# A change to a kernel

A Trainium2 kernel in raw Bass. Each change is traced through the code before it is run; then its result is given, and at the end why.

## The inputs

From the reference program:

~~~python
D_MODEL = 1024
BATCH = 1
SEQ = 256
DEPTH = 2
GRID_W = 64
CTX_LEN = 256
N_EVEN = (DEPTH + 1) // 2
N_ODD = DEPTH // 2
D_FF = 4 * D_MODEL
NORM_EPS = 1e-6
NEG_INF = -1e30
FNET_GROUPS = 8
FNET_GROUP_W = 64
FNET_W = FNET_GROUPS * FNET_GROUP_W
SSD_HEAD_DIM = 64
SSD_HEADS = 24
SSD_GROUPS = 4
SSD_HPG = SSD_HEADS // SSD_GROUPS
SSD_STATE = 128
SSD_INNER = SSD_HEADS * SSD_HEAD_DIM
SSD_CONV_DIM = SSD_INNER + 2 * SSD_GROUPS * SSD_STATE
SSD_CONV_W = 5
SSD_CHUNK = 128
EVEN_IN = FNET_W + SSD_INNER + SSD_CONV_DIM + 2 * SSD_HEADS
EVEN_MIX = FNET_W + SSD_INNER
HEAD_DIM = 64
WIN_Q_HEADS = 8
WIN_KV_HEADS = 2
WIN_GQA = WIN_Q_HEADS // WIN_KV_HEADS
WIN_RADIUS = 128
WIN_BLOCK = 128
NA_HEADS = 8
NA_ROWS = 8
NA_COLS = 16
ODD_IN = (WIN_Q_HEADS + 2 * WIN_KV_HEADS) * HEAD_DIM + 3 * NA_HEADS * HEAD_DIM
ODD_MIX = (WIN_Q_HEADS + NA_HEADS) * HEAD_DIM
ROPE_THETA = 10000.0
kernel_name = "hybrid_fourier_ssd_window_na_prefix_trunk"
~~~

The reference program's inputs, by name, type and shape:

~~~text
x: float32 [1, 256, 1024]
c: float32 [1, 1024]
ctx: float32 [1, 256, 1024]
c_ctx: float32 [1024]
w_mod: float32 [2, 1024, 6144]
b_mod: float32 [2, 6144]
norm_mix_g: float32 [2, 1024]
norm_ff_g: float32 [2, 1024]
w_ff1: float32 [2, 1024, 4096]
w_ff2: float32 [2, 4096, 1024]
w_in_even: float32 [1, 1024, 4656]
conv_w: float32 [1, 5, 2560]
conv_b: float32 [1, 2560]
dt_bias: float32 [1, 2, 24]
a_log: float32 [1, 2, 24]
d_skip: float32 [1, 24]
ssd_norm_g: float32 [1, 1536]
w_out_even: float32 [1, 2048, 1024]
w_in_odd: float32 [1, 1024, 2304]
q_norm_win: float32 [1, 64]
k_norm_win: float32 [1, 64]
sink_win: float32 [1, 8]
q_norm_na: float32 [1, 64]
k_norm_na: float32 [1, 64]
rpb_na: float32 [1, 8, 15, 31]
w_out_odd: float32 [1, 1024, 1024]
~~~

## The kernel

This version passes the check below. Parts that the changes do not touch are left out, as marked.

~~~python
import math
from contextlib import ExitStack
import concourse.bass as bass
from concourse import mybir
import numpy as np
ALU = mybir.AluOpType
ACT = mybir.ActivationFunctionType
AX = mybir.AxisListType.X
F32 = mybir.dt.float32
F32R = mybir.dt.float32r
P = 128
D = 1024
SEQ = 256
CTX = 256
T = SEQ + CTX
NCH = T // P
KT = D // P
NMOD = 6 * KT
D_FF = 4 * D
EPS = 1e-6
NEG = -1e30
GRID_W = 64
FN_W = 512
FN_T = FN_W // P
G = 4
R = 6
HD = 64
GX = R * HD
XT = GX // P
NS = 128
NH = G * R
INNER = NH * HD
COL_Z = FN_W
COL_X = COL_Z + INNER
COL_B = COL_X + INNER
COL_C = COL_B + G * NS
COL_DT = COL_C + G * NS
CONV_T = (INNER + 2 * G * NS) // P
CONV_W = 5
PADW = SEQ + CONV_W - 1
RING = 4
BASE = 16512
AHEAD = 2
LEAD = 3
FF_CHUNKS = D_FF // D
QUADS = 4
# ... lines 47 to 51 left out
MRH = 2 * MR0
HT = KT // 2
# ... lines 54 to 56 left out
MOD_WITH = (0, 1, 2, 4, 5, 7, 9, 11, 13, 14)
MOD_AFTER = (0, 2, 4, 5, 7, 8, 10, 11)
MOD_ROW, MOD_COL, MOD_ADD = 14, 15, 15
B_GEMM = (0, 1)
B_TR = 2
B_AUX = (3, 7)
B_SEG = 4
B_Y = 6
B_TOK = (4, 5, 6, 7)
X_BANKS = (3, 5, 6, 0, 1)
SCAN_F = (2, 3, 0, 1)
SCAN_B = (3, 2, 1, 0)
STATES = [("f", 2), ("b", 3), ("f", 3), ("b", 2), ("f", 0), ("b", 1)]
NQ = 16
NKH = 10
ODD_AT = {"qn": (768, SEQ), "kn": (1280, T), "qw": (0, SEQ), "kw": (512, T)}
ODD = [(kind, int(i), ODD_AT[kind][0] + P * int(i), ODD_AT[kind][1]) if kind != "v" else ("v", int(i), 640 if i == "0" else 1664 + P * int(i), T)
       for kind, i in (q.split(".") for q in ("v.0 kw.0 kn.0 kn.1 v.1 qw.0 qw.1 kn.2 qw.2 qw.3 kn.3 qn.0 v.2 qn.1 v.3 qn.2 v.4 qn.3").split())]
NORM_FF0, NORM_MIX1, NORM_FF1 = ("norm", 0, "ff"), ("norm", 1, "mix"), ("norm", 1, "ff")
LEADS = [NORM_FF0, NORM_MIX1, NORM_FF1]
LEAD_BANKS = (4, 5)
FIRST_STEP, BESIDE = 11, 8
HOISTED = 3
HI_ON_ACT = (0, 1, 2, 4, 6)
MOD_AFTER_LEAD = (3, 4, 6, 7, 8, 9, 10, 11)
def constants():
    j = np.arange(P)[:, None].astype(np.float64)
    i = np.arange(P)[None, :].astype(np.float64)
    ident = (j == i)
    tri = [j <= i, j >= i, j > i, j < i]
    ones = np.ones((P, P))
    w = np.arange(64)
    ang = 2 * np.pi * np.outer(w, w) / 64
    norm = 1.0 / math.sqrt(SEQ * 64)
    dftw = np.zeros((P, 2 * P))
    for b in range(2):
        dftw[64 * b:64 * b + 64, 64 * b:64 * b + 64] = np.cos(ang) * norm
        dftw[64 * b:64 * b + 64, P + 64 * b:P + 64 * b + 64] = np.sin(ang) * norm
    t = np.arange(SEQ)
    angl = 2 * np.pi * (np.outer(t, t) % SEQ) / SEQ
    dfts = np.zeros((P, 2, SEQ))
    for k in range(2):
        dfts[:, k, 0:EVEN_W] = np.cos(angl)[k * P:(k + 1) * P, 0:EVEN_W]
        dfts[:, k, EVEN_W:SEQ] = -np.sin(angl)[k * P:(k + 1) * P, 1:SEQ // 2]
    pick = np.zeros((P, PICK_W))
    for q in range(QUADS):
        pick[32 * q, 2 * q] = pick[32 * q + 1, 2 * q + 1] = 1
    for q in range(4):
        pick[q, 2 * QUADS + q % 2] = 1
    c0 = np.concatenate([ident] + tri[:2] + [ones, pick] + tri[2:] + [dftw, dfts.reshape(P, -1)], axis=1).astype(np.float32)
    f = (10000.0 ** (-np.arange(16, dtype=np.float32) / 16)).astype(np.float32)
    pos = np.arange(SEQ)
    row, col = (pos // GRID_W).astype(np.float32), (pos % GRID_W).astype(np.float32)
    cos = np.zeros((P, SEQ)); sin = np.zeros((P, SEQ)); perm = np.zeros((P, P))
    for p in range(P):
        d = p % 64
        axis, half, n = d // 32, (d % 32) // 16, d % 16
        a = ((row, col)[axis] * f[n]).astype(np.float32)
        cos[p] = np.cos(a)
        sin[p] = np.sin(a) * (-1 if half == 0 else 1)
        perm[p + (16 if half == 0 else -16), p] = 1.0
    dup = np.zeros((2, P, P))
    for p in range(P):
        dup[0, p % 64, p] = 1.0
        dup[1, 64 + p % 64, p] = 1.0
    heads = (j // 64 == i // 64)
    qq, kk = np.arange(P)[:, None], np.arange(P)[None, :]
    win = np.stack([np.where(kk <= qq, 0, NEG), np.where(kk >= qq, 0, NEG)], 1)
    c1 = np.concatenate([cos, sin, perm, dup[0], dup[1], heads,
                         win.reshape(P, -1)], axis=1).astype(np.float32)
    return c0, c1
ATTN = [(t, qt) for t in range(8) for qt in range(2)]
NORM0 = ("norm", 0, "mix")
PICK_W = 64
C0_A = 4 * P + PICK_W
C0_W = 6 * P + 2 * P + 2 * SEQ + PICK_W
EVEN_W = SEQ // 2 + 1
C1_W = 2 * SEQ + 4 * P + 2 * P
def script():
    s = [("vecs",)]
    pending, due = [], []
    def unit_done():
        for d in due:
            d[0] -= 1
        while due and due[0][0] <= 0:
            s.append(due.pop(0)[1])
    def mods(g, k):
        s.append(("mu", g, k))
        unit_done()
        if k == KT - 1:
            due.extend([[1, ("mrow", g)], [2, ("mcol", g)]])
    s.append(("xsq",))
    s += [("xin", f) for f in range(HT)]
    s += [("mu", 0, k) for k in (0, 1)] + [("xnt", f) for f in (0, 1)]
    s += [("mu", 0, k) for k in (2, 3, 4)] + [("xnt", f) for f in (2, 3)]
    s += [("mu", 0, k) for k in (5, 6, 7)] + [("wload", u) for u in range(2)]
    s += [("mrow", 0), ("xnt", 4), ("xnt", 5), ("mcol", 0), ("wsplit", 0), NORM0, ("xnt", 6), ("xnt", 7), ("xin", HT)]
    s += [("mu", 1, 0), ("mu", 1, 1), ("early", 0), ("mu", 1, 2), ("mu", 1, 3), ("early", 1), ("mu", 1, 4), ("mu", 1, 5),
          ("mu", 1, 6), ("mu", 1, 7), ("wload", 2), ("prime",), ("mrow", 1), ("early", 2), ("mcol", 1), ("early", 3), ("half",)]
    s += [("xin", f) for f in range(HT + 1, KT)]
    def gemm(kind, i):
        for t in pending:
            s.append(("silu" if ("taps", t) in s else "taps", t))
        s.append(("gemm", kind, i))
        pending[:] = [t for t in pending if ("silu", t) not in s]
        unit_done()
        if kind == "conv":
            pending.append(i)
    rest = [(j, k) for j in range(2, NR0) for k in range(KT)]
    dft = {2: [("dtraw",)], 3: [("dtcol",)], 4: [("dtcum",)], 5: [("arow",)], 6: [("dftw", 0)], 7: [("dfts", 0), ("dftw", 1)], 8: [("dfts", 1), ("dftw", 2)]}
    for n, (kind, t) in enumerate([("conv", t) for t in conv_tiles(0)] + [("fn", t) for t in range(FN_T)]):
        gemm(kind, t)
        for g, k in rest[MOD_WITH[n]:MOD_WITH[n + 1]]:
            mods(g, k)
        s.extend(dft.get(n, []))
    for g, k in rest[MOD_WITH[9]:]:
        mods(g, k)
    s += [("silu", t) for t in pending if ("taps", t) in s]
    pending[:] = [t for t in pending if ("silu", t) not in s]
    s += [("dfts", 2), ("dftw", 3), ("dfts", 3)]
    for g in range(G):
        zs = [("z", XT * g + i) for i in range(XT)]
        if g < G - 1:
            convs = [("conv", t) for t in conv_tiles(g + 1)]
            slots = convs + [None] * (5 - len(convs)) + zs
        else:
            slots = zs + [None] + [("outA", m) for m in range(4)]
        def slot(n):
            if slots[n]:
                gemm(*slots[n])
        def states(i, n):
            for d, ch in STATES[i:i + n]:
                s.append(("state", g, d, ch))
        def mixsplits(half, *tiles):
            if g == G - 1:
                s.extend(("mixsplit", half, f) for f in tiles)
        ch = SCAN_F
        if g == 0:
            s += [("toks", g, c_) for c_ in ch]
            s.append(("cb", g))
            s.append(("seg", g, "f", ch[0]))
        slot(0)
        states(0, 3)
        if g:
            s.append(("ysum", g - 1))
        states(3, 3)
        s.append(("seg", g, "b", ch[0]))
        mixsplits(0, 0)
        last = g == G - 1
        if last:
            s.extend(("xskip", g, i) for i in range(XT))
            s.append(("seg", g, "f", ch[1]))
        slot(1)
        if not last:
            s.extend(("xskip", g, i) for i in range(XT))
        if g:
            s.append(("ynorm", g - 1))
        mixsplits(0, 1)
        for n in range(NCH):
            if n < NCH - 1 and not last:
                s.append(("seg", g, "f", ch[n + 1]))
            if n:
                s.append(("yt", g, ch[n - 1]))
            s.append(("yoff", g, ch[n]))
            mixsplits(0, *((), (2, 3), (6, 7), ())[n])
            if last and n == 0:
                s.append(("seg", g, "b", ch[1]))
            slot(2 + n)
            if last and 0 < n < NCH - 1:
                s.append(("seg", g, "f", ch[n + 1]))
            mixsplits(0, *((), (4,), (), ())[n])
            if n < NCH - 1 and not (last and n == 0):
                s.append(("seg", g, "b", ch[n + 1]))
            mixsplits(0, *((), (5,), (), ())[n])
            s.append(("y", g, ch[n]))
        s.append(("yt", g, ch[-1]))
        slot(6)
        if g < G - 1:
            s += [("toks", g + 1, c_) for c_ in ch[:2]]
            s.append(("cb", g + 1))
            slot(7)
            s += [("toks", g + 1, c_) for c_ in ch[2:]]
            s.append(("seg", g + 1, "f", ch[0]))
        s.append(("ygate", g))
    gemm("outA", 3)
    s.append(("ysum", G - 1))
    gemm("outA", 4)
    mixsplits(1, 0, 1)
    gemm("outA", 5)
    s.append(("ynorm", G - 1))
    mixsplits(1, 2, 3)
    gemm("outA", 6)
    mixsplits(1, 4, 5)
    gemm("outA", 7)
    mixsplits(1, 6, 7)
    s.append(("vprep", NORM_FF0))
    for m in range(KT):
        gemm("outB", m)
        if m:
            s.append(("vrow", NORM_FF0, m - 1))
    s += [NORM_FF0, ("lead", NORM_FF0), ("mlp", 0), NORM_MIX1, ("lead", NORM_MIX1)]
    def attend(j):
        if j == BESIDE:
            s.append(("S", j + 1))
        if j < BESIDE:
            order = [("S", j + 1), ("PT", j), ("max", j + 1), ("O", j - 1), ("exp", j + 1)]
            if j >= 2 and j % 2 == 0:
                order += [("ohi", j // 2 - 1), ("olo", j // 2 - 1)]
        else:
            order = [("S", j + 2), ("ohi", (j - 2) // 2), ("max", j + 1), ("scale", j), ("olo", (j - 2) // 2), ("exp", j + 1), ("PT", j), ("O", j - 1)]
        for kind, i in order:
            if kind in ("ohi", "olo"):
                if j < BESIDE or j % 2 == 1:
                    s.append((kind, i))
            elif 0 <= i < len(ATTN):
                s.append((kind, i))
    for n in range(FIRST_STEP + len(ATTN) + 1):
        j = n - FIRST_STEP
        if 0 < j < BESIDE:
            s.append(("scale", j))
        if n < len(ODD):
            gemm(*ODD[n][:2])
        behind = lambda back: [o[:2] for i, o in enumerate(ODD) if max(i, 1) == n - back]
        norms = [("hnorm",) + o for o in behind(2) if o[0] != "v"]
        turns = [("rot",) + o for o in behind(3) if o[0] in ("kw", "qw")]
        if j >= 0:
            s.extend(turns)
        s.extend(("hstat",) + o for o in behind(1) if o[0] != "v")
        if j < BESIDE - 1:
            s.extend(norms)
        if j < 0:
            s.extend(turns)
        if j == 0:
            s.append(("scale", j))
        s.extend(("vtok", o[1]) for o in behind(1) if o[0] == "v")
        for q in range(2):
            s.extend(("dup", q) for o in behind(6 + q) if o[0] == "kw")
        if j >= -1:
            attend(j)
        if j >= BESIDE - 1:
            s.extend(norms)
    s += [("ohi", len(ATTN) // 2 - 1), ("olo", len(ATTN) // 2 - 1)]
    s += [("grow",), ("vprep", NORM_FF1)]
    for m in range(KT):
        gemm("outO", m)
        if m:
            s.append(("vrow", NORM_FF1, m - 1))
    s += [NORM_FF1, ("lead", NORM_FF1), ("htok",), ("mlp", 1), ("out",)]
    return s
def mlp_plan(layer, after=MOD_AFTER):
    g = [("ff1", m) for m in range(KT)] + [("ff2", m) for m in range(KT)]
    plan = []
    for n, q in enumerate(g):
        plan.append(q)
        if layer == 0 and n in after:
            plan.append(("mod", after.index(n)))
    return plan
def conv_tiles(g):
    return [12 + g, 16 + g] + [XT * g + i for i in range(XT)]
def trunk(nc, x, ctx, w_mod, vectors, w_ff1, w_ff2, w_in_even, w_dt, w_out_even, w_in_odd, rpb_na, w_out_odd,
          consts0, consts1, out):
    steps = script()
    def tile_of(w, t):
        return w[bass.ds(t, 1)].rearrange("t p k n -> (t p) k n")
    def mod_rows(layer, k, col, width):
        return w_mod[layer][P * k:P * k + P, bass.ds(col, width)]
    def source(kind, i):
        if kind == "fn":
            return tile_of(w_in_even, i)
        if kind == "z":
            return tile_of(w_in_even, COL_Z // P + i)
        if kind == "conv":
            return tile_of(w_in_even, COL_X // P + i)
        if kind in ("outA", "outB"):
            return tile_of(w_out_even, KT * (kind == "outB") + i)
        if kind == "outO":
            return tile_of(w_out_odd, i)
        return tile_of(w_in_odd, {o[:2]: o[2] for o in ODD}[(kind, i)] // P)
    unit, jobs, filled_by, freed_by, free_before = {}, {}, {}, {}, {}
    n_x = n_gemm = n_aux = n_sq = n_var = n_h = n_mix = 0
    seen = {}
    in_full = {b: 0 for b in range(8)}
    in_free = {b: 0 for b in range(8)}
    last = {}
    consumed = []
    def job(key, bank, freed=None, filled=None, n=1):
        if not filled:
            in_full[bank] += n
        if not freed:
            in_free[bank] += n
        jobs[key] = (bank, in_full[bank] - n + 1)
        filled_by[key] = filled or (f"full{bank}", jobs[key][1])
        freed_by[key] = freed or (f"free{bank}", in_free[bank])
        free_before[key] = last.get(bank)
        last[bank] = freed_by[key]
    for st in steps:
        k = st[0]
        nk = seen[k] = seen.get(k, 0) + 1
        if k == "mu":
            if st[2] == 0:
                job(("mrow", st[1]), (B_AUX[1], B_SEG, B_SEG, B_AUX[1])[st[1]], filled=("mu_used", KT * (st[1] + 1)), freed=("row_done", st[1] + 1))
        elif k == "mcol":
            job(st, B_TR, filled=("mcol_done", st[1] + 1), freed=("modc_done", st[1] + 1))
        elif k == "gemm":
            unit[st] = len(consumed)
            kind = {"fn": "uf_done", "conv": "tap_done", "z": "gate_done", "v": "vT_done"}.get(st[1])
            if kind:
                nk = seen[kind] = seen.get(kind, 0) + 1
            elif st[1][:3] == "out":
                kind, nk = "h_done", n_h + 1
                n_h += 1
            else:
                kind, nk = "sq_done", n_sq + 1
                n_sq += 1
            lead = [o[:2] for o in ODD[:2]].index(st[1:]) if st[1:] in [o[:2] for o in ODD[:2]] else None
            if lead is None:
                job(st, B_GEMM[n_gemm % 2], freed=(kind, nk))
                n_gemm += 1
            else:
                job(st, LEAD_BANKS[lead], freed=("zr_done", 2 * LEADS.index(NORM_MIX1) + lead + 1))
            consumed.append(filled_by[st])
        elif st == ("mlp", 1):
            unit[st] = len(consumed)
            assert n_gemm % 2 == 0
            for i, b in enumerate(B_GEMM):
                job(st + (b,), b, freed=("hr_done", 2 * FF_CHUNKS * KT - 1 + i), n=FF_CHUNKS * KT // 2)
            for q in range(4):
                job(("acc", q), B_TOK[q], freed=("fin_done", q + 1))
        elif k == "grow":
            for q in range(2):
                job((k, q), B_TOK[q], freed=("grow_done", q + 1))
        elif k == "htok":
            for q in range(4):
                job((k, q), B_TOK[q], freed=("htok_done", q + 1))
        elif k == "mlp":
            unit[st] = len(consumed)
            assert n_gemm % 2 == 0
            n_h += FF_CHUNKS * KT
            for i, b in enumerate(B_GEMM):
                job(st + (b,), b, freed=("h_done", n_h - 1 + i), n=FF_CHUNKS * KT)
            if st[1] == 0:
                job(st + ("mrow",), B_AUX[1], filled=("mfull_done", MG1), freed=("row_done", NR0 + MG1))
                job(st + ("mcol",), B_TR, filled=("mcol_done", NR0 + MG1), freed=("modc_done", NR0 + MG1))
            consumed += [None] * (FF_CHUNKS * 2 * KT - 4) + [(f"full{b}", in_full[b] - i) for i in (1, 0) for b in B_GEMM]
        elif k == "xin":
            n_h += 1
            job(st, X_BANKS[n_x % 5] if n_x < 8 else X_BANKS[n_x % 3], freed=("h_done", n_h))
            n_x += 1
        elif k == "xnt":
            job(st, X_BANKS[n_x % 5] if n_x < 8 else X_BANKS[n_x % 3], freed=("xnt_done", st[1] + 1))
            n_x += 1
        elif st == NORM0:
            pass
        elif k == "lead":
            j = LEADS.index(st[1])
            job(st, B_Y, filled=("shift_done", j + 1), freed=("cvec_done", j + 1))
            if st[1] != NORM_MIX1:
                for i, b in enumerate(B_GEMM):
                    job(st + (i,), LEAD_BANKS[i], filled=(f"full{b}", in_full[b] + 1), freed=("zr_done", 2 * j + i + 1))
        elif k == "norm":
            n_sq += 1
            n_var += 1
            job(st, B_AUX[0], freed=("var_done", n_var))
        elif k == "dtraw":
            job(st, B_AUX[0], freed=("dtrow_done", 1))
        elif k == "dtcol":
            job(st, B_AUX[0], freed=("dtv_done", 1))
        elif k == "arow":
            job(st, B_AUX[0], freed=("arow_done", 1))
        elif k == "dtcum":
            job(st, B_AUX[0], freed=("dtx_done", 2))
            job(st + ("tot",), B_AUX[0], freed=("dtx_done", 3))
        elif k == "dftw":
            for q in range(2):
                job(st + (q,), (B_AUX[0], B_Y)[q], freed=("vf_done", 2 * st[1] + q + 1))
        elif k == "dfts":
            n_mix += 1
            job(st, B_TR, freed=("mix_done", n_mix))
        elif k == "toks":
            job(st, (B_TR, B_Y)[nk % 2], freed=("xdt_done", nk))
        elif k == "ynorm":
            n_mix += XT
        elif k == "vtok":
            job(st, B_TR, freed=("vtok_done", nk))
        elif k == "ysum":
            n_var += 1
            job(st, B_TR, freed=("var_done", n_var))
        elif k == "state":
            job(st, (B_AUX + (B_Y,))[(nk - 1) % 3], freed=("ent_done", nk))
        elif k == "cb":
            job(st, B_AUX[0])
        elif k == "hstat":
            job(st, B_AUX[n_aux % 2 if st[1:] != ("kn", 3) and st[1] != "qn" else 1], freed=("hv_done", nk))
            n_aux += 1
        elif k == "yoff":
            for i, (q, none) in enumerate((("f", SCAN_F[0]), ("b", SCAN_B[0]))):
                if st[2] != none:
                    job(st + (q,), B_SEG + i)
        elif k == "y":
            job(st, (B_Y, B_TR)[(nk - 1) % 2])
        elif k == "rot":
            job(st, B_Y)
        elif k == "dup":
            job(st, B_TR, freed=("kd_done", st[1] + 1))
        elif k == "S":
            for par in range(2):
                job(st + (par,), (B_SEG, B_GEMM[0])[st[1] % 2 if st[1] > BESIDE else 0] + par)
        elif k == "PT":
            for par in range(2):
                job(st + (par,), (B_TR, B_AUX[0])[par], freed=("pT_done", 2 * st[1] + par + 1))
        elif k == "O" and st[1] % 2 == 0:
            t = st[1] // 2
            job(("Opair", t), B_AUX[1] if t >= 4 and t % 2 == 0 else B_Y, freed=("split_done", 5 * KT + t + 1), filled=("pv_done", 4 * t + 4))
    steps_of = lambda kind: [q for q in steps if q[0] == kind]
    gemms = steps_of("gemm")
    n_even = sum(g[1] in ("conv", "fn", "z", "outA", "outB") for g in gemms)
    loads = {("mlp", 0): gemms[n_even:n_even + LEAD]}
    for u in range(LEAD):
        loads[("wload", u)] = gemms[u:u + 1]
    for i, g in enumerate(gemms):
        loads[g] = gemms[i + LEAD:i + LEAD + 1] if (i < n_even) == (i + LEAD < n_even) else []
    with ExitStack() as stack:
        at = [BASE]
        assert BASE % 256 == 128
        def place(name, shape, dt=F32, offset=None):
            size = 4 * int(np.prod(shape[1:]))
            if offset is None:
                grain = 256 if size >= 1024 else 64
                at[0] += (at[0] % 64 and 64 - at[0] % 64) + (grain == 256) * ((BASE - at[0]) % 256 // 64 * 64)
                offset = at[0]
                at[0] += size
            assert offset + size <= 229344, (name, offset, size)
            return nc.alloc_sbuf_tensor_at(name, shape, dt, offset=offset)
        hT = place("hT", [P, KT, T])
        a_hi = place("a_hi", [P, KT, T], F32R)
        xnT = place("xnT", [P, KT, T], offset=at[0] - 4 * KT * T)
        a_lo = place("a_lo", [P, KT, T], F32R)
        raw_at = at[0]
        raw = place("raw", [P, RING, KT, P])
        w_hi = place("w_hi", [P, RING, KT, P], F32R)
        w_lo = place("w_lo", [P, RING, KT, P], F32R, offset=raw_at)
# ... lines 498 to 571 left out
        kdup = place("kdup", [P, 2, T])
        vtok = place("vtok", [P, NCH, 5 * P])
        vtok_end = at[0]
        at[0] = max(at[0], region + 2 * 16384)
# ... lines 576 to 613 left out
        mix_lo = [mixE[:, 1, k, :] if k < 2 else a_lo[:, k, :] for k in range(KT)], [b_lo[:, k, :] for k in range(KT)]
        g_q = {"qw": 28, "kw": 29, "qn": 30, "kn": 31}
        rows = nc.dram_tensor("acum_rows", (2 * G, NCH, R, P), F32, kind="Internal").ap()
        ps = stack.enter_context(nc.psum_tensor("ps", [P, 8, 512], F32))
        sem = lambda n: stack.enter_context(nc.semaphore(n))
# ... lines 619 to 632 left out
        S = {n: sem(n) for n in names}
# ... lines 634 to 641 left out
        def signalled(what):
            return S[what] if what in S else (bank_full if what[:4] == "full" else bank_free)[int(what[-1])]
        def filled(key):
            what, n = filled_by[key]
            return signalled(what), n
        def emptied(key):
            what, n = free_before[key]
            return signalled(what), n
        def filling(key):
            return bank_full[jobs[key][0]]
        def ledger():
            counts, last_result = {}, []
            def signal(s_):
                counts[s_] = counts.get(s_, 0) + 1
                last_result[:] = [s_, counts[s_]]
                return s_
            def freeing(key):
                what, n = freed_by[key]
                last_result[:] = [signalled(what), n]
                return signalled(what)
            def latest():
                return tuple(last_result)
            return signal, freeing, latest, counts
        def operands(st):
            if st[1] in ("outA", "outB"):
                half = int(st[1] == "outB")
                return mix_hi[half], mix_lo[half]
            if st[1] == "outO":
                return attn_hi, attn_lo
            return a_hi, a_lo
        odd_tokens = {o[:2]: o[3] for o in ODD}
        def tokens(st):
            return odd_tokens.get(st[1:], SEQ if st[1] == "outO" else T)
        norms = steps_of("norm")
        norm_n = {st: i for i, st in enumerate(norms)}
        h_before = {("norm", 0, "mix"): KT, ("norm", 0, "ff"): 3 * KT,
                    ("norm", 1, "mix"): (3 + FF_CHUNKS) * KT, ("norm", 1, "ff"): (4 + FF_CHUNKS) * KT}
# ... lines 679 to 683 left out
        yo_n = count("yoff")
        qk_n = {q[1:]: i for q, i in count("gemm", ("qn", "kn", "qw", "kw")).items()}
        hn_n, rot_n = count("hnorm"), count("rot")
        hi_on_act = {q: i for i, q in enumerate([q for q in steps if q[0] == "mixsplit" and (q[1] == 1 or q[2] < 2)])}
        cb_n, hstats = count("cb"), steps_of("hstat")
        dirs = {"f": 0, "b": 1}
        scans = {"f": SCAN_F, "b": SCAN_B}
# ... lines 691 to 706 left out
        def step_used(st, f):
            if f < KT - 1:
                return pair_used, (KT - 1) * LEADS.index(st) + f + 1
            return lead_full[st][1]
        reader = {("norm", 0, "ff"): ("gemm", "outA", KT - 1),
                  ("norm", 1, "mix"): ("mlp", 0), "attn": ("gemm", "v", 4), ("norm", 1, "ff"): ("gemm", "outO", KT - 1)}
        def readers(st):
            r = reader.get(st)
            if r and r[0] == "mlp":
                return [(bank_full[b], jobs[r + (b,)][1] - 1 + FF_CHUNKS * KT) for b in B_GEMM]
            return [filled(r)] if r else []
        def entering(d, ch):
            i = scans[d].index(ch) - 1
            return None if i < 0 else i
        def y_jobs(g, ch):
            return [q for q in [("y", g, ch), ("yoff", g, ch, "f"), ("yoff", g, ch, "b")] if q in jobs]
        def st_S(i, par):
            return ("S", i, par)
        def exponential_done(i, par):
            if ATTN[i][0] < 4:
                return exp_done, i + 1
            what, n = freed_by[st_S(i, par)]
            return signalled(what), n
        def decay_tile(c):
            return eys[3] if c == 14 else eys[c % 3]
        def head_col(st):
            return NH * dirs[st[2]] + R * st[1]
        def rms_of(st):
            if st[0] == "norm":
                return None
            return nt[:, qk_n[st[1:]] % 2, 0:odd_tokens[st[1:]]]
        def ktile(kind, i):
            if kind[0] == "q":
                return qT[:, i + 4 * (kind == "qn"), :]
            return kT[:, i + (kind == "kn"), :]
        def slot_free(u):
            what, n = consumed[u - RING]
            return signalled(what), n
        def loop_slot_free(st, n):
            k, back = (n - RING, 0) if n >= RING else (n - RING + 2 * KT, 1)
            b, first = jobs[st + (B_GEMM[k % 2],)]
            return bank_full[b], first + k // 2 - back * KT, KT
        def moving_rows(w_, u, half):
            return w_[:, u % RING, 4 * half:4 * half + 4, :].rearrange("p k n -> p (k n)")
# ... lines 751 to 753 left out
        def _(sp):
            def load(u, src):
                if u >= RING:
                    sp.wait_ge(*slot_free(u))
                sp.dma_start(raw[:, u % RING, :, :], src).then_inc(raw_in[u % RING], 16)
            def fetch(n):
                j, kk = n // KT, n % KT
                if j < 2:
                    if n >= MRH:
                        sp.wait_ge(mu_used, n - MRH + 1)
                    src = mod_rows(0, kk, 0, 2 * D).rearrange("p (a c) -> p a c", a=2)[:, :, 4 * P * j:4 * P * j + 4 * P]
                    sp.dma_start(mhalf[:, n % MRH, :, :], src).then_inc(modh_in[n % MRH], 16)
                    return
                m = n - 2 * KT
                sp.wait_ge(mu_used, n - MR0 + 1 if m >= MR0 else 2 * KT)
                sp.dma_start(mring[:, m % MR0, :], mod_rows(0, kk, QUADS * MI0 * P * (j - 1), QUADS * MI0 * P)).then_inc(mod_in[m % MR0], 16)
            def fetch_rows(c):
                g, ch = seg_l[2 * c][1], seg_l[2 * c][3]
                for di in range(2):
                    sp.dma_start(decay_tile(c)[:, di, :, :], rows[G * di + g, ch:ch + 1, :, :].broadcast_to([P, R, P])).then_inc(rows_in[c % 3][di], 16)
            for st in steps:
# ... lines 775 to 824 left out
                    def fetch(cc, n, first):
                        k, back = (n - RING) % (2 * KT), int(n < RING)
                        if first and back:
                            sp.wait_ge(*slot_free(u0 + n))
                        elif k < KT:
                            sp.wait_ge(bank_full[B_GEMM[k % 2]], j0[k % 2] + k // 2 - back * (KT // 2) + cc * (KT // 2))
                        else:
                            sp.wait_ge(unit_done, k - KT + 1 - back * KT + cc * KT)
                        src = tile_of((w_ff1, w_ff2)[n >= KT], cc * KT + (FF_CHUNKS * KT + n % KT))
                        sp.dma_start(raw[:, (u0 + n) % RING, :, :], src).then_inc(raw_in[(u0 + n) % RING], 16)
# ... lines 835 to 839 left out
                elif st[0] == "mlp":
                    L = st[1]
# ... lines 842 to 905 left out
        def _(act):
            signal, freeing, latest, counts = ledger()
            def high(u, passes=0):
                act.wait_ge(raw_in[u % RING], 16 * (u // RING + 1) + passes)
                nc.scalar.activation(w_hi[:, u % RING, :, :], raw[:, u % RING, :, :], ACT.Copy).then_inc(hi_done, 1)
            def shift_high(st):
                L, sh = st[1], shift_of[st]
                act.wait_ge(modc_done, mods_ready[st])
                nc.scalar.activation(shp[:, :, 0:2], mod[:, L, sh:sh + KT, :], ACT.Copy).then_inc(signal(shh_done), 1)
            def plain_high(st, f):
# ... lines 916 to 931 left out
                for i in range(ntok // SEQ):
                    nc.scalar.activation(u32[:, f % 2, SEQ * i:SEQ * i + SEQ], hT[:, f, SEQ * i:SEQ * i + SEQ], ACT.Copy,
                                         scale=coefA[:, f, i:i + 1]).then_inc(signal(act_seq), 1)
                act.wait_ge(*latest())
                nc.scalar.activation(a_hi[:, f, c_:c_ + ntok], u32[:, f % 2, 0:ntok], ACT.Copy).then_inc(signal(vhi_done), 1)
            act.dma_start(vec[:, :, :], vectors).then_inc(vec_in, 16)
            act.dma_start(c0[:, 0:C0_A], consts0[:, 0:C0_A]).then_inc(c0_in, 16)
            for st in steps:
                k = st[0]
                if k == "vecs":
                    act.wait_ge(vec_in, 16)
                    nc.scalar.activation(sct[:, :, :], vt[:, 2, 12:28].rearrange("p (s t) -> p t s", s=2), ACT.Tanh,
                                             scale=0.5).then_inc(signal(th0_done), 1)
                    nc.scalar.activation(nega[:, :], bc[:, 0:48], ACT.Exp).then_inc(signal(th0_done), 1)
                elif k == "xsq":
# ... lines 947 to 950 left out
                    act.wait_ge(consts_set, 2)
                    nc.scalar.activation(xstat[:, 1, :], xstat[:, 0, :], ACT.Sqrt, scale=1.0 / D, bias=eps[:, 0:1]).then_inc(signal(xrms_done), 1)
                elif st == NORM0 or k == "half":
                    h = int(k == "half")
                    act.wait_ge(coef_half, h + 1)
                    for f in range(HT * h, HT * h + HT):
# ... lines 957 to 959 left out
                        for i in range(2):
                            nc.scalar.activation(u32[:, f % 2, SEQ * i:SEQ * i + SEQ], xnT[:, f, SEQ * i:SEQ * i + SEQ], ACT.Identity,
                                                 bias=mod[:, 0, f, i:i + 1], scale=coefA[:, f, i:i + 1]).then_inc(signal(xu_done if i else act_seq), 1)
                        if f == 1:
                            high(1)
# ... lines 965 to 968 left out
                elif k == "norm":
# ... lines 970 to 977 left out
                    act.wait_ge(*filled(st))
                    nc.scalar.activation(sq[:, 1, 0:ntok], ps[:, b, 0:ntok], ACT.Ln, scale=1.0 / D, bias=eps[:, 0:1]).then_inc(signal(var_done), 1)
                    act.wait_ge(*latest())
                    nc.scalar.activation(sq[:, 1, 0:ntok], sq[:, 1, 0:ntok], ACT.Exp, scale=-0.5).then_inc(signal(rstd_done), 1)
                    if st == NORM_FF1:
                        act.wait_ge(*filled(("lead", st)))
# ... lines 984 to 986 left out
                    for f in range(KT):
# ... lines 988 to 992 left out
                        for i in range(ntok // SEQ):
                            last_half = i == ntok // SEQ - 1
                            nc.scalar.activation(u32[:, f % 2, SEQ * i:SEQ * i + SEQ], nt[:, f % 2, SEQ * i:SEQ * i + SEQ], ACT.Identity,
                                                 bias=mod[:, st[1], shift_of[st] + f, i:i + 1], scale=coefA[:, f, i:i + 1]).then_inc(signal(uo_done if last_half else act_seq), 1)
                        if f in HI_ON_ACT:
                            act.wait_ge(*latest())
# ... lines 999 to 1009 left out
                elif k == "dtcol":
                    act.wait_ge(dtv_done, 1)
                    nc.scalar.activation(dts["t2"][:, :, :], dts["tmp"][:, :, :], ACT.Abs).then_inc(signal(act_seq), 1)
                    act.wait_ge(*latest())
                    nc.scalar.activation(dts["t3"][:, :, :], dts["t2"][:, :, :], ACT.Exp, scale=-1.0).then_inc(signal(dte_done), 1)
                    act.wait_ge(*latest())
                    nc.scalar.activation(dts["ea"][:, :, :], dts["t3"][:, :, :], ACT.Ln, bias=1.0).then_inc(signal(dtln_done), 1)
# ... lines 1017 to 1061 left out
                elif k == "gemm":
# ... lines 1063 to 1065 left out
                    if st[1] == "conv":
# ... lines 1067 to 1073 left out
                        if n >= 2:
                            act.wait_ge(xbc_done, n - 1)
                        nc.scalar.activation(cacc[:, n % 2, :], ps[:, b, :], ACT.Identity, scale=convwT[:, CONV_W // 2, st[2]:st[2] + 1],
                                             bias=convbT[:, st[2]:st[2] + 1]).then_inc(signal(tap_done), 1)
                    elif st[1] == "z":
# ... lines 1079 to 1082 left out
                        else:
                            act.wait_ge(mcol_done, NR0)
                        nc.scalar.activation(zt[:, :], ps[:, b, :], ACT.Tanh, scale=0.5).then_inc(signal(zt_done), 1)
                    elif st[1] in ("qn", "kn", "qw", "kw"):
                        ntok = tokens(st)
                        act.wait_ge(*filled(st))
# ... lines 1089 to 1093 left out
                    elif st[1] == "v":
                        act.wait_ge(*filled(st))
                        if st[2] >= 1:
                            act.wait_ge(*filled(("vtok", st[2] - 1)))
                        nc.scalar.activation(vT[:, :], ps[:, b, :], ACT.Copy).then_inc(signal(vT_done), 1)
                elif k == "toks":
# ... lines 1100 to 1109 left out
                elif k == "xskip":
# ... lines 1111 to 1114 left out
                    nc.scalar.activation(mixF[:, FN_T + XT * g + i, :], xbc[:, g % 2, 2 + i, :], ACT.Copy,
                                         scale=dsk[:, XT * g + i:XT * g + i + 1]).then_inc(signal(xskip_done), 1)
                elif k == "vtok":
                    b = jobs[st][0]
                    act.wait_ge(*filled(st))
                    nc.scalar.activation(vtok[:, :, P * st[1]:P * st[1] + P], ps[:, b, :].rearrange("p (c d) -> p c d", c=NCH), ACT.Copy).then_inc(signal(vtok_done), 1)
                elif k == "seg":
                    n, di = seg_n[st], dirs[st[2]]
# ... lines 1123 to 1126 left out
                    for r in range(R):
                        nc.scalar.activation(ey[:, di, r, :], ey[:, di, r, :], ACT.Relu, scale=-1.0,
                                             bias=acum[:, st[3], head_col(st) + r:head_col(st) + r + 1]).then_inc(signal(act_seq), 1)
                    act.wait_ge(*latest())
                    nc.scalar.activation(ey[:, di, :, :], ey[:, di, :, :], ACT.Exp, scale=-1.0).then_inc(signal(seg_done), 1)
                elif k == "ygate":
                    g = st[1]
                    act.wait_ge(gated, g + 1)
                    nc.scalar.activation(gate[:, :, :], mixF[:, FN_T + XT * g:FN_T + XT * g + XT, :], ACT.Square).then_inc(signal(ysq_done), 1)
                elif k == "ysum":
                    b = jobs[st][0]
                    act.wait_ge(*filled(st))
                    nc.scalar.activation(gate[:, XT - 1, :], ps[:, b, :], ACT.Ln, scale=0.25 / GX, bias=eps[:, 0:1]).then_inc(signal(var_done), 1)
                    act.wait_ge(*latest())
                    nc.scalar.activation(gate[:, XT - 1, :], gate[:, XT - 1, :], ACT.Exp, scale=-0.5).then_inc(signal(rstd_done), 1)
                elif k == "hstat":
                    if qk_n[st[1:]] == 0:
                        act.preload_act_table_set("natural_log_exp_and_others")
# ... lines 1145 to 1147 left out
                    act.wait_ge(*filled(st))
                    nc.scalar.activation(rms_of(st), ps[:, b, 0:odd_tokens[st[1:]]], ACT.Ln, scale=1.0 / HD,
                                         bias=eps[:, 0:1]).then_inc(signal(act_seq), 1)
                    act.wait_ge(*latest())
                    nc.scalar.activation(rms_of(st), rms_of(st), ACT.Exp, scale=-0.5).then_inc(signal(hs_done), 1)
                elif k == "mixsplit" and st in hi_on_act:
                    _, half, f = st
# ... lines 1155 to 1194 left out
                elif k == "mlp":
                    L = st[1]
# ... lines 1197 to 1257 left out
        def _(dve):
            v = nc.vector
            signal, freeing, latest, counts = ledger()
            def low(u, passes=0):
                dve.wait_ge(hi_done, u + 1 + passes)
                v.tensor_tensor(w_lo[:, u % RING, :, :], raw[:, u % RING, :, :], w_hi[:, u % RING, :, :].bitcast(F32),
                                ALU.subtract).then_inc(lo_done, 1)
            def gating(st):
                n, i, b = z_n[st], st[2] % XT, jobs[st][0]
                dve.wait_ge(zt_done, n + 1)
                if i == 0 and n:
                    dve.wait_ge(*filled(("ysum", st[2] // XT - 1)))
                v.scalar_tensor_tensor(out=gate[:, i, :], in0=zt[:, :], scalar=1.0, in1=ps[:, b, :],
                                           op0=ALU.add, op1=ALU.mult).then_inc(signal(gate_done), 1)
            def residual(st, key, m, L, gate_tile):
                b = jobs[key][0]
                dve.wait_ge(*filled(key))
                halves = tokens(st) // SEQ
                for i in range(halves):
                    hs = hT[:, m, SEQ * i:SEQ * i + SEQ]
                    v.scalar_tensor_tensor(out=hs, in0=ps[:, b, SEQ * i:SEQ * i + SEQ],
                                               scalar=mod[:, L, gate_tile, i:i + 1], in1=hs, op0=ALU.mult, op1=ALU.add).then_inc(signal(h_done if i == halves - 1 else dve_seq), 1)
# ... lines 1280 to 1292 left out
            def plain_low(st, f):
                j, ntok, c_ = LEADS.index(st), width_of[st], first_col[st]
                dve.wait_ge(vhi_done, KT * j + f + 1)
                v.tensor_tensor(a_lo[:, f, c_:c_ + ntok], u32[:, f % 2, 0:ntok], a_hi[:, f, c_:c_ + ntok].bitcast(F32), ALU.subtract).then_inc(vsplit_done, 1)
            v.memset(coefA[:, 0, 0:1], 0.0).then_inc(signal(hid_done), 1)
            v.memset(coefA[:, 0, 1:2], 0.0).then_inc(signal(hid_done), 1)
            for st in steps:
# ... lines 1300 to 1374 left out
                    def scaled(f):
                        if KT * j + f >= 2:
                            dve.wait_ge(uo_done, KT * j + f - 1)
                        v.tensor_tensor(nt[:, f % 2, 0:ntok], hT[:, f, 0:ntok], rms, ALU.mult).then_inc(signal(nt_done), 1)
# ... lines 1379 to 1587 left out
                    def one_pass(cc, first, last):
                        for n in range(2 * KT):
                            if not (last and n >= 2 * KT - AHEAD) and not (first and n < HOISTED):
                                low(u0 + n + AHEAD, cc * (2 * KT))
                            if n < KT:
                                dve.wait_ge(hq_done, h0 + n + 1 + cc * KT)
                                v.tensor_copy(b_hi[:, n, 0:SEQ], hq[:, n % 2, 0:SEQ]).then_inc(hidhi_done, 1)
                                dve.wait_ge(hidhi_done, h0 + n + 1 + cc * KT)
                                v.tensor_tensor(b_lo[:, n, 0:SEQ], hq[:, n % 2, 0:SEQ], b_hi[:, n, 0:SEQ].bitcast(F32),
                                                ALU.subtract).then_inc(hid_done, 1)
# ... lines 1598 to 1601 left out
                elif k == "mlp":
                    L = st[1]
# ... lines 1604 to 1658 left out
                elif k == "hnorm":
                    dve.wait_ge(hs_done, qk_n[st[1:]] + 1)
                    dve.wait_ge(qraw_done, qk_n[st[1:]] + 1)
                    x_ = ktile(*st[1:])
                    key = ("hstat",) + st[1:]
                    r_, b = rms_of(key), jobs[key][0]
                    c_ = u32[:, 0, 0:odd_tokens[st[1:]]]
# ... lines 1666 to 1676 left out
                elif k == "rot":
# ... lines 1678 to 1684 left out
                    v.tensor_tensor(x_, rp[:, 0, :], rp[:, 1, :], ALU.add).then_inc(signal(rope_done), 1)
                elif k == "dup":
                    b = jobs[st][0]
                    dve.wait_ge(*filled(st))
                    v.tensor_copy(kdup[:, st[1], :], ps[:, b, :]).then_inc(signal(kd_done), 1)
                elif k == "max":
# ... lines 1691 to 1714 left out
                    else:
                        v.tensor_scalar(sm[:, 0, i % 3, :], sm[:, 3, i % 3, :], -1.0, None, ALU.mult).then_inc(signal(max_done), 1)
                elif k == "scale":
                    i = st[1]
                    t, qt = ATTN[i]
# ... lines 1720 to 1747 left out
        def _(pe):
            mm = nc.tensor.matmul
            def product(out_ap, n, hi, lo, ntok, ready=None):
                for k in range(KT):
                    if ready:
                        pe.wait_ge(ready[0], ready[1] + k)
                    for j, (w_, x_) in enumerate(((w_hi, hi), (w_hi, lo), (w_lo, hi))):
                        ins = mm(out_ap, w_[:, n % RING, k, :], (x_[k][:, 0:ntok] if type(x_) is list else x_[:, k, 0:ntok]), start=(k == 0 and j == 0), stop=(k == KT - 1 and j == 2))
                return ins
            def pair_product(outs, tiles_, hi, lo, ntok, ready, second_waits, ks=range(KT)):
                def part(i, k):
                    for j, (w_, x_) in enumerate(((w_hi, hi), (w_hi, lo), (w_lo, hi))):
                        ins = mm(outs[i], w_[:, tiles_[i] % RING, k, :], (x_[k][:, 0:ntok] if type(x_) is list else x_[:, k, 0:ntok]), start=(k == 0 and j == 0), stop=(k == KT - 1 and j == 2))
                    return ins
# ... lines 1762 to 1770 left out
            def row_product(b, unit_, kk, width):
                for q in range(QUADS):
                    ins = mm(ps[32 * q:32 * q + 32, b, 0:width], sil32[:, kk, :], unit_[:, width * q:width * q + width],
                             start=(kk == 0), stop=(kk == KT - 1), skip_group_check=True)
                return ins
            def columns(b, n):
                for i in range(n):
                    ins = mm(ps[:, b, 2 * QUADS * i:2 * QUADS * i + 2 * QUADS], mrow[:, P * i:P * i + P], pick, start=True, stop=True)
                return ins
            n_sq = 0
            for st in steps:
# ... lines 1782 to 1835 left out
                    def part(i, kk):
                        for q, (w_, x_) in enumerate(((w_hi, a_hi), (w_hi, a_lo), (w_lo, a_hi))):
                            ins = mm(ps[:, LEAD_BANKS[i], 0:ntok], w_[:, slot + i, kk, :], x_[:, kk, c_:c_ + ntok], start=(kk == 0 and q == 0), stop=(kk == KT - 1 and q == 2))
                        return ins
# ... lines 1840 to 2034 left out
                    def quarter(q, u, m, begin, end):
                        t, half = q // 2, q % 2
                        for j, (x_, w_) in enumerate(((b_hi, w_hi), (b_hi, w_lo), (b_lo, w_hi))):
                            ins = mm(ps[:, B_TOK[q], :], x_[:, m, P * t:P * t + P], moving_rows(w_, u, half), start=(begin and j == 0), stop=(end and j == 2))
                        return ins
                    def rows_of_h():
                        pe.wait_ge(h_done, mlp_h[1])
                        for q in range(4):
                            t, half = q // 2, q % 2
                            key = ("htok", q)
                            b = jobs[key][0]
                            if free_before[key]:
                                pe.wait_ge(*emptied(key))
                            for i in range(4):
                                ins = nc.tensor.transpose(ps[:, b, P * i:P * i + P], hT[:, 4 * half + i, P * t:P * t + P], ident)
                            ins.then_inc(filling(key), 1)
# ... lines 2051 to 2087 left out
                elif k == "mlp":
                    L = st[1]
# ... lines 2090 to 2139 left out
                    with pe.Fori(1, FF_CHUNKS, 1) as cc:
                        one_pass(cc, False)
                elif k == "hstat":
                    ntok = odd_tokens[st[1:]]
                    n_sq += 1
# ... lines 2145 to 2150 left out
                    mm(ps[:, b, 0:ntok], cuts["heads"], sq[:, qk_n[st[1:]] % 2, 0:ntok], start=True, stop=True).then_inc(filling(st), 1)
                elif k == "vtok":
                    pe.wait_ge(vT_done, st[1] + 1)
                    b = jobs[st][0]
# ... lines 2155 to 2159 left out
                elif k == "rot":
# ... lines 2161 to 2164 left out
                    mm(ps[:, b, 0:SEQ], cuts["perm"], ktile(*st[1:])[:, 0:SEQ], start=True, stop=True).then_inc(filling(st), 1)
                elif k == "dup":
                    pe.wait_ge(rope_done, rot_n[("rot", "kw", 0)] + 1)
                    b = jobs[st][0]
                    if free_before[st]:
                        pe.wait_ge(*emptied(st))
                    mm(ps[:, b, :], cuts[f"dup{st[1]}"], kT[:, 0, :], start=True, stop=True).then_inc(filling(st), 1)
                elif k == "S":
                    i = st[1]
# ... lines 2174 to 2197 left out
                elif k == "O":
# ... lines 2199 to 2208 left out
                    for kk in range(NCH):
                        for par in range(2):
                            col = HD * (t // 2) if t < 4 else P + HD * (2 * (t - 4) + par)
                            ins = mm(ps[HD * par:HD * par + HD, b, P * qt:P * qt + P], vtok[:, kk, col:col + HD], pT[:, i % 2, par, P * kk:P * kk + P],
                                     start=(kk == 0), stop=(kk == NCH - 1), skip_group_check=True)
                            if kk == NCH - 1:
                                ins.then_inc(pv_done, 1)
_INS = ["x", "ctx", "w_mod", "vectors", "w_ff1", "w_ff2", "w_in_even", "w_dt", "w_out_even", "w_in_odd", "rpb_na", "w_out_odd"]
def vectors(inputs):
    get = lambda name: np.asarray(inputs[name])
    out = np.zeros((P, 4, P), np.float32)
    cols = [get("b_mod").reshape(-1, P), get("norm_mix_g").reshape(-1, P), get("norm_ff_g").reshape(-1, P)]
    out[:, 0, :] = np.concatenate(cols).T
    out[:, 1, 0:120] = np.concatenate([get("conv_w")[0].reshape(-1, P), get("conv_b")[0].reshape(-1, P)]).T
    cols = [get("ssd_norm_g")[0].reshape(-1, P), get("c").reshape(-1, P), get("c_ctx").reshape(-1, P)]
    cols += [np.tile(get(name), (1, 2)) for name in ("q_norm_win", "k_norm_win", "q_norm_na", "k_norm_na")]
    out[:, 2, 0:32] = np.concatenate(cols).T
    out[:, 3, :] = np.concatenate([get(name).reshape(-1) for name in ("a_log", "dt_bias", "d_skip", "sink_win")])
    return out
def tiled(w):
    a = np.asarray(w)
    a = a.reshape(-1, a.shape[-2] // D, KT, P, a.shape[-1] // P, P)
    return a.transpose(0, 1, 4, 3, 2, 5).reshape(-1, P, KT, P)
def neighbour_bias(rpb):
    rows = np.arange(SEQ) // GRID_W
    cols = np.arange(SEQ) % GRID_W
    r = rows[None, :] - rows[:, None] + 7
    c = np.clip(cols[None, :] - cols[:, None] + 15, 0, 30)
    first = np.clip(cols - 8, 0, GRID_W - 16)[:, None]
    inside = (cols[None, :] >= first) & (cols[None, :] < first + 16)
    a = np.where(inside, np.asarray(rpb)[0][:, r, c], np.float32(NEG))
    return a.reshape(8, 2, P, SEQ).transpose(2, 1, 0, 3)
def laid_out(inputs):
    arrays = {name: np.asarray(inputs[name]) for name in _INS if name not in ("w_dt", "vectors")}
    arrays["vectors"] = vectors(inputs)
    w_in = arrays["w_in_even"][0]
    arrays["w_dt"] = w_in[:, COL_DT:].reshape(KT, P, 2 * NH).transpose(1, 0, 2)
    arrays["w_in_even"] = tiled(w_in[:, :COL_DT])
    for name in ("w_ff1", "w_ff2", "w_out_even", "w_in_odd", "w_out_odd"):
        arrays[name] = tiled(arrays[name])
    rows = np.asarray(inputs["w_ff2"])[1].reshape(-1, P, KT, P)
    arrays["w_ff2"] = np.concatenate([arrays["w_ff2"][:FF_CHUNKS * KT], rows])
    arrays["rpb_na"] = neighbour_bias(arrays["rpb_na"])
    return {name: np.ascontiguousarray(arrays[name]) for name in _INS}
def kernel(**inputs):
# ... lines 2254 to 2261 left out
    for name, a in arrays.items():
        maps[f"in_{name}"] = a
        args.append(nc.dram_tensor(f"in_{name}", a.shape, _mybir.dt.from_np(a.dtype), kind="ExternalInput").ap())
    args.append(nc.dram_tensor("out_0", (1, SEQ, D), _mybir.dt.float32, kind="ExternalOutput").ap())
# ... lines 2266 to 2269 left out
~~~

## The check

Each version is built for the chip and then run in the instruction-level simulator with its race detector on. The run must end, and the outputs must be finite and agree with the reference within bounds. A version can fail by a data race, a semaphore race, a deadlock, NaN or inf, wrong values, a read of memory that it has not written, or a refusal by the build. The simulator fills memory that was never written with NaN and refuses most reads of bytes that still belong to an earlier tile.

## Change 1, to the kernel above

~~~diff
--- before.py
+++ after.py
@@ -272,29 +272,25 @@
                 s.append((kind, i))
     for n in range(FIRST_STEP + len(ATTN) + 1):
         j = n - FIRST_STEP
-        if 0 < j < BESIDE:
+        if 0 <= j < BESIDE:
             s.append(("scale", j))
         if n < len(ODD):
             gemm(*ODD[n][:2])
         behind = lambda back: [o[:2] for i, o in enumerate(ODD) if max(i, 1) == n - back]
         norms = [("hnorm",) + o for o in behind(2) if o[0] != "v"]
         turns = [("rot",) + o for o in behind(3) if o[0] in ("kw", "qw")]
-        if j >= 0:
+        stats = [("hstat",) + o for o in behind(1) if o[0] != "v"]
+        values = [("vtok", o[1]) for o in behind(1) if o[0] == "v"]
+        if j < 0:
+            s.extend(stats + norms + turns + values)
+            for q in range(2):
+                s.extend(("dup", q) for o in behind(6 + q) if o[0] == "kw")
+            if j == -1:
+                attend(j)
+        else:
             s.extend(turns)
-        s.extend(("hstat",) + o for o in behind(1) if o[0] != "v")
-        if j < BESIDE - 1:
-            s.extend(norms)
-        if j < 0:
-            s.extend(turns)
-        if j == 0:
-            s.append(("scale", j))
-        s.extend(("vtok", o[1]) for o in behind(1) if o[0] == "v")
-        for q in range(2):
-            s.extend(("dup", q) for o in behind(6 + q) if o[0] == "kw")
-        if j >= -1:
             attend(j)
-        if j >= BESIDE - 1:
-            s.extend(norms)
+            s.extend(stats + norms + values)
     s += [("ohi", len(ATTN) // 2 - 1), ("olo", len(ATTN) // 2 - 1)]
     s += [("grow",), ("vprep", NORM_FF1)]
     for m in range(KT):
~~~

### Trace

1. The diff has two hunks' worth of edits, all in `script()`, in the loop over `n` (28 trips, `j = n - 11`).
   - `if 0 < j < BESIDE` becomes `0 <= j < BESIDE`: `("scale", 0)` moves ahead of `gemm` and `turns` at n=11.
   - For `j < 0` the order becomes stats, norms, turns, values, dups, then `attend` only at j=-1.
   - For `j >= 0` the order becomes turns, `attend(j)`, stats, norms, values; the `dup` lines are gone there.
   - Buffers behind these steps: PSUM banks 2, 3, 6, 7, `nt`, `sq`, `u32`, `vtok`, `kT`, `qT`; semaphores `hv_done`, `hs_done`, `vtok_done`, `pT_done`, `full*`. No shape or address changes.

2. Trips with j < 0. The old order was hstat, norms (since -1 < 7), turns, vtok, dup, then attend if j=-1. The new branch emits the same list in the same order. For n=0..10 the script is identical.

3. Is a `dup` lost? `behind(6 + q)` selects `kw.0`, index 1, so the dups fall at n=7 and n=8, j=-4 and j=-3. Both lie in the branch that keeps them. The `kdup` writes remain.

4. `("scale", 0)` moves. It needs `exp(0)`, which `attend(-1)` emits at n=10 after `S(0)` and `max(0)`, all earlier in every engine's walk. Its consumer `PT(0)` is in `attend(0)`, later. Trips j=1..7 already had scale ahead of gemm and turns. The body of `scale` is largely left out; a scratch shared with `rot` cannot be read off. It is emitted exactly once for each of 0..7, and `attend` emits it for j=8 and up.

5. Which projections fall in j >= 0? From `ODD`:
   - hstat: kn.3 at j=0, qn.0 at j=1, qn.1 at j=3, qn.2 at j=5, qn.3 at j=7.
   - hnorm: qw.3 at j=0, kn.3 at j=1, qn.0 at j=2, qn.1 at j=4, qn.2 at j=6, qn.3 at j=8.
   - rot: qw.2 at j=0, qw.3 at j=1.
   - vtok: v.2 at j=2, v.3 at j=4, v.4 at j=6.

   The hstat, hnorm and vtok steps now follow `attend(j)`, while from j=7 the norms already did.

6. Does `attend(j)` consume something that is now emitted after it? For j<8 it issues `S(j+1)`, with pair `t = (j+1)//2`.
   - `S(4)` (qw.2) is at j=3 and `S(6)` (qw.3) at j=5; their rots are at j=0 and 1.
   - `S(8)` (qn.0) is at j=7; its norm is at j=2.
   - At j=8 `S(9)` and `S(10)` are issued; qn.1 was normalised at j=4.
   - `S(12)` at j=10 needs qn.2 (j=6), `S(14)` at j=12 needs qn.3 (j=8), and kn.3 is ready from j=1.

   Every producer remains at least two trips ahead.

7. The same for values. `O` reads `col = P + HD * (2 * (t - 4) + par)` for t>=4, so t=5 needs vtok 2. `O(10)` is in `attend(11)`, and vtok 2 is emitted at j=2. t=6 starts at `O(12)`, j=13, against j=4; t=7 at `O(14)`, j=15, against j=6. Tiles 0 and 1 were filled at n=2 and n=5. The reads stay covered provided the waits (left out) name those tiles, and their producers precede them in script order.

8. rot at j=1 reads qw.3, whose hnorm moved behind `attend(0)`. It still precedes the turns of n=12 in DVE's walk, and PE's rot is later in script than hnorm. Bank 6 order is unchanged: rot at j=0 and j=1, then `Opair 0`, whose job is made at `O(0)` in `attend(1)`, after the turns.

9. Bank 2 is the real exchange. At j=2 the old order was vtok 2, then `PT(2)` par 0; now `PT(2)` comes first. The job table is rebuilt from the steps: `free_before[key] = last.get(bank)`. Thus vtok 2 takes `pT_done` 5 as its predecessor, and `PT(3)` takes `vtok_done` 3. Fill numbers for `full2` come from the same walk, so ACT's `act.wait_ge(*filled(st))` uses the new number. Does PE's vtok wait on that predecessor? Lines 2155 to 2159 are left out; the printed `dup` has `if free_before[st]: pe.wait_ge(*emptied(st))`, and vtok already shared bank 2 with PT and dup before the change. The number 2i+par+1 was already a release count in trips without a vtok, where the next PT waited on it.

10. Could step 9 form a cycle? PE at j=2 runs `S(3)`, `PT(2)`, `O(1)`, then vtok. vtok needs the pT copy of step `PT(2)`, which needs `PT(2)` filled, itself after `scale(2)`. ACT evacuates vtok after `exp(3)`, which needs `max(3)`, hence `S(3)`. All are earlier in the script. vtok also needs `vT_done` from gemm v.2 at n=12. The next ACT write of `vT`, v.3 at n=14, waits on `filled(("vtok", 2))`, emitted at n=13. No edge points forward.

11. Banks 3 and 7. From kn.3 on, all hstats use bank 7 (`else 1`), and PT par 1 uses bank 3. hstat kn.3's predecessor is qw.3 (count 7, odd, bank 7), so `hv_done` needs hnorm qw.3 at j=0. DVE runs `max(1)` and then that hnorm, waiting on `hs_done` of the trip before; PE's hstat waits after `PT(0)`. At j=1 hstat qn.0 likewise waits on hnorm kn.3 of the same trip, and that hnorm needs nothing from hstat qn.0. The last hstat, qn.3 at j=7, precedes `Opair 4` on bank 7 at j=9, whose `free_before` names hnorm qn.3 at j=8. The chain closes.

12. `nt` and `sq` parity: `rms_of` uses `qk_n % 2`. Relative order among hstats and hnorms is unchanged: hstat k, then hnorm k-1 when adjacent. The `sq` slot written by gemm k is read by hstat k-2 in an earlier trip. The guards on lines 1089-1093 and 1145-1147 are left out, but no pair that they order changes sides. `u32[:, 0]` as hnorm scratch now follows `max` and ohi/olo on DVE rather than preceding them; the softmax bodies are mostly omitted, though norms already ran after `attend` at j=8.

13. Could ACT stall? At trip j it runs gemm work, exp(j+1), hstat, vtok. gemm(n) waits on PE's hstats of earlier trips. PE's `PT(j)` waits on `scale(j)`, first in DVE's trip, which needs `exp(j)` from ACT's earlier trip. PE's `S(j+1)` on banks 4 and 5 waits for releases by softmax step j. Progress holds through the last trip, j=16, where only `O(15)` and the split steps remain.

14. Weighing: every job number follows the step list, every read found has its producer earlier, and no cycle appears. The riskiest new access is vtok's transpose into bank 2 right after `PT(j)`; `free_before[key] = last.get(bank)` gives it the pT release. What remains is an unseen guard that relied on the old order. The forecast is that this reordering passes.

Verdict before the run: it passes the check (chance of passing: 86 in 100).

### Result

The version passed the check. It also gave the right result on a Trainium2 chip.

## Why change 1 passed

A near version deadlocked:

~~~text
DeadlockException: Deadlock detected!
simulate(): machine quiescent with 15 timeline(s) still parked — deadlock:
  Core 0: PE waits for DVE, DVE waits for PE.
  The program has branches, so an instruction said to be still to come may never run.
  Core 0: PE is stuck at I-9501 (Matmult, kernel.py:2160): split_done (Sem182) is 40 and must be >= 41. DVE I-5036 (TensorTensor, kernel.py:1732) would add 1, but comes 22 instructions after I-4999, where DVE is stuck; 15 more instructions would add to it.
  Core 0: DVE is stuck at I-4999 (EventSemaphore, just before kernel.py:1677): bank_full6 (Sem106) is 37 and must be >= 38. PE I-9501 (Matmult, kernel.py:2160) would add 1, but PE is stuck at it; 2
~~~

From that version to this one:

~~~diff
--- before.py
+++ after.py
@@ -289,6 +289,7 @@
                 attend(j)
         else:
+            s.extend(turns)
             attend(j)
-            s.extend(turns + stats + norms + values)
+            s.extend(stats + norms + values)
     s += [("ohi", len(ATTN) // 2 - 1), ("olo", len(ATTN) // 2 - 1)]
     s += [("grow",), ("vprep", NORM_FF1)]
~~~

Bank 6 is the tight place. `rot` takes it by `job(st, B_Y)`. `("Opair", t)` also takes it at `O(2t)`, except for t=4 and t=6, which take bank 7, with `freed=("split_done", 5 * KT + t + 1)`, which is 41 for t=0. `O(0)` is emitted in `attend(1)`; `ohi` 0 and `olo` 0, which follow `O(1)`, only in `attend(2)`. The last rotation, qw.3, falls at j=1.

In this version `s.extend(turns)` stands before `attend(j)`, so both late rotations (j=0 and 1) get bank 6 before Opair 0 holds it. The kernel before the change had the same protection: for `j >= 0` it emitted `turns` ahead of everything that follows the gemm.

The near version put `turns` behind `attend(j)`. At j=1 qw.3's rotation then inherited Opair 0's release. The message fits: PE is stuck at I-9501, a Matmult, with `split_done` at 40 and 41 needed; DVE I-5036 would add it, but comes 22 instructions after I-4999, where DVE waits for `bank_full6` to reach 38, which I-9501 itself would supply. That this is qw.3's rotation follows from 41, Opair 0's number, and from the line: the near version is five lines shorter than the printed kernel, so its line 2160 is the `mm` with `cuts["perm"]` under `rot`.

The deciding rule comes from the code: a bank is granted in script order, so a job must not stand between another job and the release that it waits for, if the engine that gives that release, walking the script in order, must first wait for the job itself.

The trace in hindsight. The forecast was right. Step 8 decided it: rotations at j=0 and j=1, then Opair 0, "after the turns". It did not spell out that the release comes only in `attend(2)`, and step 14 named the bank 2 transpose as riskiest instead.

Two details of step 13 are false. `scale(j)` is "first in DVE's trip" only up to j=7; from j=8 `attend` emits it behind `max(j+1)`. And "`S(j+1)` on banks 4 and 5" fails at j=8, where `S(9)` is odd and above `BESIDE`, so it takes banks 0 and 1.

Steps 4, 9 and 12 rested partly on left-out lines: the `scale` body, the `vtok` wait on PE, and the `nt`, `sq` and `u32` guards. The pass shows that none of these broke in the simulator run, and the chip run gave the right result.

To carry over. When steps of a script that also assigns PSUM banks are reordered, list each moved step's new predecessor on its bank and find where that predecessor's release is emitted; if the release comes later in the script than the moved step, in-order engines can wait on each other for ever.
